# Rescheduling the tail of the expert loop (down-projection, row scaling, scatter waits) and moving one short-attention transpose copy between engines

A Trainium2 kernel in raw Bass, reviewed for correctness before it was run.

## The reference

~~~python
import jax, jax.numpy as jnp
from jax import lax
import numpy as np
D_MODEL = 1024
BATCH = 1
SEQ = 256
DEPTH = 1
DEC_BATCH = 1
DEC_SEQ = 1024
PAST_LEN = 512
GRID_W = 64
HEAD_DIM = 128
N_HEADS = D_MODEL // HEAD_DIM
N_KV_HEADS = N_HEADS // 4
Q_BLOCK = 128
ROPE_THETA = 10000.0
ATTN_W = N_HEADS * HEAD_DIM
KV_W = N_KV_HEADS * HEAD_DIM
POOL_WINDOWS = (2, 4, 8, 16)
POOL_GROUPS = len(POOL_WINDOWS)
POOL_W = D_MODEL // 2
POOL_GC = POOL_W // POOL_GROUPS
IN_W = ATTN_W + 2 * KV_W + POOL_W + 2 * D_MODEL
N_EXP_GROUPS = 4
EXP_PER_GROUP = 4
N_EXPERTS = N_EXP_GROUPS * EXP_PER_GROUP
TOP_K = 2
D_EXPERT = 256
EPS = 1e-6
kernel_name = "hybrid_diffusion_prefix_gqa_pool_hiermoe_step"
def rms_norm(x, g):
    xf = x.astype(jnp.float32)
    y = xf * lax.rsqrt(jnp.mean(xf * xf, axis=-1, keepdims=True) + EPS)
    return (y * g.astype(jnp.float32)).astype(x.dtype)
def axial_rope_tables(n_tokens):
    rows = n_tokens // GRID_W
    t = jnp.arange(rows * GRID_W)
    row = (t // GRID_W).astype(jnp.float32)
    col = (t % GRID_W).astype(jnp.float32)
    nf = HEAD_DIM // 4
    freq = ROPE_THETA ** (-jnp.arange(nf, dtype=jnp.float32) / nf)
    ang = jnp.concatenate([row[:, None] * freq, col[:, None] * freq], axis=-1)
    return jnp.cos(ang), jnp.sin(ang)
def apply_axial_rope(x, cos, sin):
    xf = x.astype(jnp.float32)
    half = HEAD_DIM // 2
    nf = half // 2
    c = cos[None, :, None, :]
    s = sin[None, :, None, :]
    def rot(xh, ch, sh):
        x1, x2 = xh[..., :nf], xh[..., nf:]
        return jnp.concatenate([x1 * ch - x2 * sh, x2 * ch + x1 * sh], axis=-1)
    xr = rot(xf[..., :half], c[..., :nf], s[..., :nf])
    xc = rot(xf[..., half:], c[..., nf:], s[..., nf:])
    return jnp.concatenate([xr, xc], axis=-1).astype(x.dtype)
def block_attention(q, k, v):
    b, lq = q.shape[0], q.shape[1]
    nb = lq // Q_BLOCK
    grp = N_HEADS // N_KV_HEADS
    qb = q.reshape(b, nb, Q_BLOCK, N_KV_HEADS, grp, HEAD_DIM).transpose(1, 0, 2, 3, 4, 5)
    scale = HEAD_DIM ** -0.5
    def one_block(qi):
        s = jnp.einsum('bqkgd,bskd->bkgqs', qi, k).astype(jnp.float32) * scale
        p = jax.nn.softmax(s, axis=-1).astype(v.dtype)
        return jnp.einsum('bkgqs,bskd->bqkgd', p, v)
    o = lax.map(one_block, qb)
    return o.transpose(1, 0, 2, 3, 4, 5).reshape(b, lq, ATTN_W)
def multiscale_pool(xp, w_pool, pool_scale):
    b, l, _ = xp.shape
    xf = xp.astype(jnp.float32)
    cs = jnp.concatenate([jnp.zeros((b, 1, POOL_W), jnp.float32), jnp.cumsum(xf, axis=1)], axis=1)
    t = jnp.arange(l)
    outs = []
    for gi, w in enumerate(POOL_WINDOWS):
        lo = jnp.clip(t - w // 2, 0, l)
        hi = jnp.clip(t + w // 2, 0, l)
        sl = slice(gi * POOL_GC, (gi + 1) * POOL_GC)
        csg = cs[:, :, sl]
        s = jnp.take(csg, hi, axis=1) - jnp.take(csg, lo, axis=1)
        cnt = (hi - lo).astype(jnp.float32)[None, :, None]
        outs.append(s / cnt - xf[:, :, sl])
    d = jnp.stack(outs, axis=2).astype(xp.dtype)
    y = jnp.einsum('blgc,gce->blge', d, w_pool).reshape(b, l, POOL_W)
    return y * pool_scale
def hierarchical_moe(h, w_rg, w_re, w_g, w_u, w_d):
    b, l, d = h.shape
    x = h.reshape(b * l, d)
    xf = x.astype(jnp.float32)
    g_logits = xf @ w_rg.astype(jnp.float32)
    p_group = jax.nn.softmax(g_logits, axis=-1)
    g_sel = jnp.argmax(g_logits, axis=-1)
    p_sel = jnp.take_along_axis(p_group, g_sel[:, None], axis=-1)
    e_logits = (xf @ w_re.astype(jnp.float32)).reshape(-1, N_EXP_GROUPS, EXP_PER_GROUP)
    e_in = jnp.take_along_axis(e_logits, g_sel[:, None, None], axis=1)[:, 0]
    top_v, top_i = lax.top_k(e_in, TOP_K)
    w_top = jax.nn.softmax(top_v, axis=-1) * p_sel
    eid = g_sel[:, None] * EXP_PER_GROUP + top_i
    gate = jnp.sum(jax.nn.one_hot(eid, N_EXPERTS, dtype=jnp.float32) * w_top[..., None], axis=1)
    hid = jax.nn.silu(jnp.einsum('td,edf->tef', x, w_g)) * jnp.einsum('td,edf->tef', x, w_u)
    hid = hid * gate[:, :, None].astype(hid.dtype)
    y = jnp.einsum('tef,efd->td', hid, w_d)
    return y.reshape(b, l, d)
def trunk_layer(x, cvec, rope, ctx_kv, lp):
    b, l, _ = x.shape
    mod = jnp.einsum('bd,de->be', jax.nn.silu(cvec), lp['w_ada']) + lp['b_ada']
    sh1, sc1, gt1, sh2, sc2, gt2 = jnp.split(mod[:, None, :], 6, axis=-1)
    h = rms_norm(x, lp['norm1_g']) * (1 + sc1) + sh1
    proj = h @ lp['w_in']
    cuts = [ATTN_W, ATTN_W + KV_W, ATTN_W + 2 * KV_W, ATTN_W + 2 * KV_W + POOL_W,
            ATTN_W + 2 * KV_W + POOL_W + D_MODEL]
    q, k, v, xp, ga, gb = jnp.split(proj, cuts, axis=-1)
    q = rms_norm(q.reshape(b, l, N_HEADS, HEAD_DIM), lp['q_norm_g'])
    k = rms_norm(k.reshape(b, l, N_KV_HEADS, HEAD_DIM), lp['k_norm_g'])
    v = v.reshape(b, l, N_KV_HEADS, HEAD_DIM)
    k_ctx_out, v_ctx_out = k, v
    if rope is not None:
        q = apply_axial_rope(q, rope[0], rope[1])
        k = apply_axial_rope(k, rope[0], rope[1])
    if ctx_kv is not None:
        k_all = jnp.concatenate([ctx_kv[0].astype(k.dtype), k], axis=1)
        v_all = jnp.concatenate([ctx_kv[1].astype(v.dtype), v], axis=1)
    else:
        k_all, v_all = k, v
    attn = block_attention(q, k_all, v_all)
    pool = multiscale_pool(xp, lp['w_pool'], lp['pool_scale'])
    merged = jax.nn.sigmoid(ga) * (attn @ lp['w_branch_a']) + jax.nn.sigmoid(gb) * (pool @ lp['w_branch_b'])
    x = x + gt1 * (merged @ lp['w_out'])
    h2 = rms_norm(x, lp['norm2_g']) * (1 + sc2) + sh2
    x = x + gt2 * hierarchical_moe(h2, lp['w_router_group'], lp['w_router_expert'],
                                   lp['w_exp_gate'], lp['w_exp_up'], lp['w_exp_down'])
    return x, k_ctx_out, v_ctx_out
def setup_inputs(seed: int = 0) -> dict:
    key = jax.random.key(seed)
    ks = jax.random.split(key, 26)
    f32 = jnp.float32
    nrm = lambda k, shape, s: jax.random.normal(k, shape, f32) * s
    return {
        'x_prompt': nrm(ks[0], (BATCH, SEQ, D_MODEL), 1.0),
        'x_sample': nrm(ks[1], (DEC_BATCH, DEC_SEQ, D_MODEL), 1.0),
        'cache_k': nrm(ks[2], (DEC_BATCH, DEPTH, PAST_LEN, N_KV_HEADS, HEAD_DIM), 1.0),
        'cache_v': nrm(ks[3], (DEC_BATCH, DEPTH, PAST_LEN, N_KV_HEADS, HEAD_DIM), 1.0),
        'c': nrm(ks[4], (DEC_BATCH, D_MODEL), 1.0),
        'c_ctx': nrm(ks[5], (D_MODEL,), 1.0),
        'norm1_g': 1.0 + nrm(ks[6], (DEPTH, D_MODEL), 0.02),
        'norm2_g': 1.0 + nrm(ks[7], (DEPTH, D_MODEL), 0.02),
        'w_ada': nrm(ks[8], (DEPTH, D_MODEL, 6 * D_MODEL), 0.5 * D_MODEL ** -0.5),
        'b_ada': nrm(ks[9], (DEPTH, 6 * D_MODEL), 0.02),
        'w_in': nrm(ks[10], (DEPTH, D_MODEL, IN_W), D_MODEL ** -0.5),
        'q_norm_g': 1.0 + nrm(ks[11], (DEPTH, HEAD_DIM), 0.02),
        'k_norm_g': 1.0 + nrm(ks[12], (DEPTH, HEAD_DIM), 0.02),
        'w_pool': nrm(ks[13], (DEPTH, POOL_GROUPS, POOL_GC, POOL_GC), POOL_GC ** -0.5),
        'pool_scale': 1.0 + nrm(ks[14], (DEPTH, POOL_W), 0.02),
        'w_branch_a': nrm(ks[15], (DEPTH, ATTN_W, D_MODEL), ATTN_W ** -0.5),
        'w_branch_b': nrm(ks[16], (DEPTH, POOL_W, D_MODEL), POOL_W ** -0.5),
        'w_out': nrm(ks[17], (DEPTH, D_MODEL, D_MODEL), D_MODEL ** -0.5),
        'w_router_group': nrm(ks[18], (DEPTH, D_MODEL, N_EXP_GROUPS), D_MODEL ** -0.5),
        'w_router_expert': nrm(ks[19], (DEPTH, D_MODEL, N_EXPERTS), D_MODEL ** -0.5),
        'w_exp_gate': nrm(ks[20], (DEPTH, N_EXPERTS, D_MODEL, D_EXPERT), D_MODEL ** -0.5),
        'w_exp_up': nrm(ks[21], (DEPTH, N_EXPERTS, D_MODEL, D_EXPERT), D_MODEL ** -0.5),
        'w_exp_down': nrm(ks[22], (DEPTH, N_EXPERTS, D_EXPERT, D_MODEL), D_EXPERT ** -0.5),
        'final_norm_g': 1.0 + nrm(ks[23], (D_MODEL,), 0.02),
    }
def reference(x_prompt, x_sample, cache_k, cache_v, c, c_ctx, norm1_g, norm2_g, w_ada, b_ada, w_in,
              q_norm_g, k_norm_g, w_pool, pool_scale, w_branch_a, w_branch_b, w_out,
              w_router_group, w_router_expert, w_exp_gate, w_exp_up, w_exp_down, final_norm_g):
    rope = axial_rope_tables(x_sample.shape[1])
    cvec_ctx = jnp.broadcast_to(c_ctx[None, :], (x_prompt.shape[0], D_MODEL))
    xp, xs = x_prompt, x_sample
    new_k, new_v = [], []
    for i in range(DEPTH):
        lp = {
            'norm1_g': norm1_g[i], 'norm2_g': norm2_g[i], 'w_ada': w_ada[i], 'b_ada': b_ada[i],
            'w_in': w_in[i], 'q_norm_g': q_norm_g[i], 'k_norm_g': k_norm_g[i],
            'w_pool': w_pool[i], 'pool_scale': pool_scale[i], 'w_branch_a': w_branch_a[i],
            'w_branch_b': w_branch_b[i], 'w_out': w_out[i], 'w_router_group': w_router_group[i],
            'w_router_expert': w_router_expert[i], 'w_exp_gate': w_exp_gate[i],
            'w_exp_up': w_exp_up[i], 'w_exp_down': w_exp_down[i],
        }
        xp, kc, vc = trunk_layer(xp, cvec_ctx, None, None, lp)
        new_k.append(kc)
        new_v.append(vc)
        xs, _, _ = trunk_layer(xs, c, rope, (cache_k[:, i], cache_v[:, i]), lp)
    y_prompt = rms_norm(xp, final_norm_g)
    y_sample = rms_norm(xs, final_norm_g)
    new_cache_k = jnp.stack(new_k, axis=1)
    new_cache_v = jnp.stack(new_v, axis=1)
    return (y_prompt, y_sample, new_cache_k, new_cache_v)
_drawn_inputs = setup_inputs
def setup_inputs(seed=0):
    import zlib
    import numpy as np
    out = dict(_drawn_inputs(seed))
    spreads = {}
    factors = {'cache_k': 8.0,
     'cache_v': 8.0,
     'norm1_g': 2.887,
     'norm2_g': 5.567,
     'q_norm_g': 8.0,
     'k_norm_g': 3.092,
     'pool_scale': 8.0,
     'final_norm_g': 2.902}
    for name, (base, spread) in spreads.items():
        noise = np.random.default_rng([zlib.crc32(name.encode()), seed]).standard_normal(out[name].shape)
        drawn = base * np.exp(spread * noise) if base else spread * noise
        out[name] = __import__('jax').numpy.asarray(drawn.astype(out[name].dtype))
    for name, factor in factors.items():
        out[name] = (out[name] * factor).astype(out[name].dtype)
    return out
~~~

## The kernel before

This version passed the check below.

Parts that the change does not touch are left out, as marked.

~~~python
from collections import namedtuple
from contextlib import ExitStack
import numpy as np
import concourse.bass as bass
from concourse import mybir
ALU = mybir.AluOpType
ACT = mybir.ActivationFunctionType
AX = mybir.AxisListType
F32 = mybir.dt.float32
F32R = mybir.dt.float32r
I32 = mybir.dt.int32
P = 128
D = 1024
CTX, LAT, PAST = 256, 1024, 512
TOK = CTX + LAT
TILES = TOK // P
CTX_TILES = CTX // P
KC = D // P
HEADS, KV, HD = 8, 2, 128
GRP = HEADS // KV
KEYS = TOK + PAST
KEY_TILES = KEYS // P
LAT_KEYS = LAT + PAST
EG, EPG, NE, FE = 4, 4, 16, 256
NR = EG + NE
EPS = 1e-6
GRID_W, THETA = 64, 10000.0
PAIR = 2 * P
QUAD = 32
N_ADA = 6 * D // PAIR
GROUPS = [(0, 512), (512, 512), (1024, 256)]
STREAMS = [(0, CTX), (CTX, LAT)]
PADW = 8
XPW = 4 * PADW + TOK
XSEG = [(PADW, 0, CTX), (3 * PADW + CTX, CTX, LAT)]
HALF = TILES // 2
HOME, T = 2, 108
FILLS = -(-TOK // T)
HOMES = HOME * NE
WHOLE = float(3 << 22)
SPARE = max(min(k * -(-(TOK - HOME * T) // T), (2 * TOK - (HOME * T - T + 1) * k) // T) for k in range(1, NE + 1))
SLOTS = HOMES + SPARE
# ... lines 43 to 55 left out
def build(nc, io, last_block=99):
    with ExitStack() as ctx:
# ... lines 58 to 61 left out
        passed = nc.alloc_semaphore("passed")
        def sem(name):
            early.append(nc.alloc_semaphore(name))
            return early[-1]
        KB = 1024
        RA, RHL, RKV, RW, RS, RC = 0, 40 * KB, 120 * KB, 176 * KB, 200 * KB, 205 * KB
        psum = ctx.enter_context(nc.psum_tensor("psum", [P, 4096], F32))
# ... lines 69 to 153 left out
        XP_PAIRS, GATE_PAIRS, Q_PAIRS = 2, 7, 4
        G0, Q0, K0, V0, L0 = 2, 9, 13, 14, 15
        N_PAIRS = 16
# ... lines 157 to 159 left out
        AUX = (3072, 3584)
        ROWS_AT = AUX[0]
        SCALE = HD ** -0.5
        SHORTS = 4
        SHORT_PV = 1024
        def turned_at(z, c):
            return par_sets[z == 0] + 512 * c
        FIRST = (0, 4, 1, 5, 2, 6, 3, 7)
        X_BUFS = 3
        Q_PARTS = ((2, 6, 8), (3, 8, 10), (0, 0, 3), (1, 3, 6))
# ... lines 170 to 173 left out
        with nc.Block() as block:
# ... lines 175 to 259 left out
            def _(pe):
# ... lines 261 to 422 left out
                def short_turn(z):
# ... lines 424 to 429 left out
                    else:
                        pe.wait_ge(s["s_out_a"], z)
                        pe.wait_ge(s["s_out_d"], z)
                    for c in range(2):
                        for h in range(GRP):
                            o = turned_at(z, c) + h * P
                            mm = pe.transpose(psum[:, o:o + P], sprob[:, h, c * P:(c + 1) * P], ident[:])
                        mm.then_inc(s["s_turned"], 1)
                def short_value(z):
                    if z == 0:
# ... lines 440 to 451 left out
                pe.wait_ge(s["s_out_a"], 1)
                pe.wait_ge(s["s_out_d"], 1)
                project(L0, 1, hooks={1: both((short_score, 2), (short_turn, 1)), 2: both((short_value, 0)), 3: both((short_value, 1)),
                                      4: both((short_score, 3), (short_turn, 2)), 6: both((short_value, 2), (short_turn, 3))},
                        inside=both((short_value, 3)))
            @block.scalar
            def _(act):
# ... lines 459 to 577 left out
                def short_exp(z):
                    act.wait_ge(s["s_neg_max"], z + 1)
                    act.wait_ge(s["s_turned"], 2 * z)
                    for g in range(GRP):
                        nc.scalar.activation(sprob[:, g, :], psum[:, AUX[0] + CTX * g:AUX[0] + CTX * (g + 1)], ACT.Exp,
                                             bias=short_nmax[:, g:g + 1], scale=q_tab[:, z % 2, z // 2, 0, g:g + 1], accum_out=short_sum[:, g:g + 1]).then_inc(s["s_exped"], 1)
                def short_turned(z):
                    act.wait_ge(s["s_turned"], 2 * z + 1)
                    if z < 2:
                        act.wait_ge(s["v_ps"], 3 * z + 3)
                        act.wait_ge(s[f"vout{z}"], 16)
                    else:
                        act.wait_ge(s["s_pv"], z - 1)
                    nc.scalar.copy(sprobT[z % 2][0][:], psum[:, turned_at(z, 0):turned_at(z, 0) + 512]).then_inc(s["s_out_a"], 1)
                def short_values(z):
                    act.wait_ge(s["s_pv"], z + 1)
                    nc.scalar.copy(qT[:, z // 2 * GRP:(z // 2 + 1) * GRP, z % 2 * P:(z % 2 + 1) * P],
                                   psum[:, SHORT_PV:SHORT_PV + 512].rearrange("p (h n) -> p h n", n=P)).then_inc(s["s_pv_out"], 1)
                k_high(0)
                split(L0, 0)
                v_rows(0)
                k_high(1)
                act.wait_ge(s["ck_in"], 16)
                nc.scalar.copy(kT_hi[:, :, TOK:KEYS], kc_raw[:]).then_inc(s["cache_hi"], 1)
                split(L0, 1)
                v_rows(1)
                act.wait_ge(s["q_fin"], HEADS)
# ... lines 605 to 608 left out
                v_out(4)
                short_turned(0)
                short_exp(1)
                act.wait_ge(s["mm0"], L0 + 1)
                nc.scalar.activation(gst_late[0][:], psum[:, par_sets[0]:par_sets[0] + TOK], ACT.Sigmoid).then_inc(s["late_raw"], 1)
                short_exp(2)
                short_turned(1)
                short_values(0)
                short_values(1)
                short_exp(3)
                short_turned(2)
                short_values(2)
                short_turned(3)
                short_values(3)
            @block.gpsimd
# ... lines 624 to 669 left out
            def _(dve):
# ... lines 671 to 849 left out
                own.step(nc.vector.tensor_scalar(q_neg, q_scale, -1.0, None, ALU.mult))
                def short_low(z):
                    dve.wait_ge(s["s_scored"], z + 1)
                    dve.wait_ge(s["s_exped"], GRP * z)
                    own.step(nc.vector.reduce_max(short_max_[:], psum[:, AUX[0]:AUX[0] + GRP * CTX].rearrange("p (g k) -> p g k", k=CTX), AX.X))
                    nc.vector.tensor_tensor(short_nmax[:], short_max_[:], q_tab[:, z % 2, z // 2, 1, :], ALU.mult).then_inc(s["s_neg_max"], 1)
                def short_norm(z):
                    dve.wait_ge(s["s_exped"], GRP * (z + 1))
                    own.step(nc.vector.reciprocal(short_inv[:], short_sum[:]))
                    nc.vector.tensor_tensor(sprob[:], sprob[:], short_inv[:].unsqueeze(2).broadcast_to([P, GRP, CTX]), ALU.mult).then_inc(s["s_normed"], 1)
                def short_turned(z):
                    dve.wait_ge(s["s_turned"], 2 * z + 2)
                    if z < 2:
                        dve.wait_ge(s["v_ps"], 3 * z + 3)
                        dve.wait_ge(s[f"vout{z}"], 16)
                    else:
                        dve.wait_ge(s["s_pv"], z - 1)
                    nc.vector.tensor_copy(sprobT[z % 2][1][:], psum[:, turned_at(z, 1):turned_at(z, 1) + 512]).then_inc(s["s_out_d"], 1)
                def v_out(n):
                    dve.wait_ge(s["v_ps"], n + 1)
                    nc.vector.tensor_copy(*v_chunk(n)).then_inc(s["v_out_d"], 1)
                dve.wait_ge(s["q_fin"], HEADS)
                dve.wait_ge(s["k_lo"], 2)
                v_out(1)
                short_low(0)
                v_out(3)
                v_out(5)
                short_norm(0)
                for z in range(SHORTS):
                    if z < SHORTS - 1:
                        short_low(z + 1)
                    short_turned(z)
                    if z < SHORTS - 1:
                        short_norm(z + 1)
        if last_block == 1:
            return dict(vals=vals, qT=qT, kT_hi=kT_hi, kT_lo=kT_lo, mods=mods)
        nc.clear_and_free_semaphores(early)
        nc.all_engine_barrier()
        pool_hi = at("pool_hi", [P, 4, TOK], F32R, RKV)
        pool_lo = at("pool_lo", [P, 4, TOK], F32R, RKV + 20 * KB)
        pool_raw = [at(f"pool_raw{k}", [P, TOK], F32, o) for k, o in enumerate((RS, RW + 16 * KB, RHL + 10 * KB, RHL + 15 * KB))]
        mrow = [at(f"mrow{m}", [P, P], F32, RKV + 52 * KB + 512 * m) for m in range(2)]
        wb_hi = [at(f"wb_hi{q}", [P, 4, P], F32R, RW + 4 * q * KB) for q in range(4)]
        wb_raw = [at(f"wb_raw{q}", [P, 4, P], F32, RW + (4 * q + 2) * KB) for q in range(4)]
        wb_lo = [at(f"wb_lo{q}", [P, 4, P], F32R, RW + (4 * q + 2) * KB) for q in range(4)]
        A_AT = (RW + 16 * KB, RW + 8 * KB)
# ... lines 896 to 900 left out
        WO_AT = [RKV + (32 + 4 * k) * KB for k in range(6)] + [RW, RW + 4 * KB]
# ... lines 902 to 908 left out
        h2 = [at(f"h2_{j}", [P, D], F32, RHL + (64 + 4 * j) * KB) for j in range(2)]
        gt2_row = [at(f"gt2_row{q}", [P, KC, P], F32, o) for q, o in enumerate((RA + 16 * KB, RHL + 8 * KB))]
        gt2_lat = gt2_row[1][:].rearrange("p k n -> p (k n)")
        gate_w = [at(f"gate_w{j}", [P, D], F32, RHL + (12 + 4 * j) * KB) for j in range(2)]
# ... lines 913 to 927 left out
        GB_IN, WO_IN = 16, 32
        X_IN = [48] * KC + [16] * (TILES - KC)
        Y_IN = [n + 16 for n in X_IN]
        loaded = [sem(f"b3_loaded{k}") for k in range(6)]
        row_in = {(n, q): loaded[2 * i + q] for i, n in enumerate(("m2", "sh2", "gt1")) for q in range(2)}
        POOL_IN = 16
        ROW_IN = {"m2": 32, "sh2": 32, "gt1": 16}
        ROW_AT = {"gt1": 2 * KC, "sh2": 3 * KC, "gt2": 5 * KC, "m2": 6 * KC}
# ... lines 936 to 946 left out
        TP, PV, SPREAD = 2048, 3584, 1536
# ... lines 948 to 992 left out
        EARLY = TILES - 3
        PARTS = [(0, EARLY), (EARLY, TILES)]
# ... lines 995 to 1058 left out
        gu_hi = [at(f"gu_hi{q}", [P, 2, KC, 2 * P], F32R, RKV + 16 * q * KB) for q in range(2)]
        dn_hi = [at(f"dn_hi{q}", [P, 2, D], F32R, RKV + (32 + 8 * q) * KB) for q in range(2)]
        dn_raw = [at(f"dn_raw{q}", [P, 2, D], F32, RKV + (48 + 8 * q) * KB) for q in range(2)]
        dn_lo = [at(f"dn_lo{q}", [P, 2, D], F32R, RKV + (48 + 8 * q) * KB) for q in range(2)]
        xg = [at(f"xg{j}", [P, D], F32, RA + (32 + 4 * j) * KB) for j in range(2)]
        xT = [at(f"xT{q}", [P, KC, 4 * T], F32R, (RW + 8 * KB, RHL + 60 * KB)[q]) for q in range(2)]
# ... lines 1065 to 1067 left out
        sig, hid = ([at(f"{n}{c}", [P, 2 * T], F32, RHL + o * KB + 896 * c) for c in range(2)] for n, o in (("sig", 52), ("hid", 54)))
        hid_hi = [at(f"hid_hi{q}", [P, 2, 2 * T], F32R, (RS + 2 * KB, RHL + 78 * KB)[q]) for q in range(2)]
        hid_lo = [at(f"hid_lo{q}", [P, 2, 2 * T], F32R, (RW + 22 * KB, RS)[q]) for q in range(2)]
        x_s = at("x_s", [P, KC, T], F32, RW + 8 * KB)
        sig_s, hid_s = (at(n, [P, 2, P], F32, RHL + o * KB) for n, o in (("sig_s", 48), ("hid_s", 49)))
# ... lines 1073 to 1077 left out
        XT_PS, GU_PS, HT_PS, Y_PS = 2048, ((0, 512), (1024, 1536)), 1024, 3072
        def at_start(e, r):
            return isinstance(e, int) and e < 2 and r
        def turned_at(o):
            return psum[:, o:o + 1024].rearrange("p (b n) -> p b n", n=512)[:, :, 0:4 * T].rearrange("p b (k t) -> p b k t", t=T)
        x_turned = turned_at(XT_PS)
        for n in ("pool_c xg0 xg1 turned x_hi x_lo gu_in00 gu_in01 gu_in10 gu_in11 dn_in0 dn_in1 gu_hi gu_lo dn_hi dn_lo "
                  "gu gu_x gu_s prod sig hid hid_hi hid_lo down gate_in gate_w y y_st0 y_st1").split():
            s["e_" + n] = sem("b5_" + n)
        for n in "rows final all".split():
            s["f_" + n] = sem("b6_" + n)
        for n in "pool_c in turned xT gu sig hid_s hid hid_turned hidT gate_w down y y_st".split():
            s["o_" + n] = sem("b5b_" + n)
        def products(c):
            return psum[:, GU_PS[c][0]:GU_PS[c][0] + 1024].rearrange("p (h n) -> p h n", n=512)
        def over_experts(eng, step, own=None, per=0):
            step(0, 0)
            step(1, 1)
            with eng.Fori(0, NE // 2 - 2) as i:
                if own:
                    own.enter(i, 2 * per)
                for q in range(2):
                    step(2 * i + q + 2, q)
                if own:
                    own.leave(NE // 2 - 2)
            step(NE - 2, 0)
            step(NE - 1, 1)
        def last_rows(e, r):
            return not more(e, 1) and r == 1
        def later(e, n):
            return not isinstance(e, int) or e >= n
        def more(e, n):
            return not isinstance(e, int) or e + n < NE
        LG, SHIFT, COUNTS, IDS, WEIGHTS = 3072, 3584, 512, 3840, 1536
        RANKS = (3584, 0)
        IDS_S = 1024
        TURN = 2048
        def if_spare(eng, body):
            n = eng.value_load(n_spare[0:1, 0:1], min_val=0, max_val=SPARE)
            with eng.If(n > 0):
                body()
        y = [at(f"y_{t}", [P, D], F32, RKV + 4 * t * KB) for t in range(TILES)]
        def total(t):
            return x1[:, t, :] if t < CTX_TILES else y[t][:]
        LOADED = (0, 2, 1, 3) + tuple(range(4, TILES))
        ENDED = ((2, 4), (0, 2), (4, 7), (7, TILES))
# ... lines 1124 to 1128 left out
        with nc.Block() as block:
            @block.sync
            def _(sp):
# ... lines 1132 to 1236 left out
                def load_dn(e, q):
                    sp.wait_ge(s["e_down"], 2 * e - 2)
                    sp.dma_start(dn_raw[q][:], w_dn[bass.ds(e, 1)].rearrange("o p k n -> p (o k) n")).then_inc(s[f"e_dn_in{q}"], 16)
                def step(e, q):
                    if more(e, 2):
                        load_gu(e + 2, q, 0)
                        load_gu(e + 2, q, 1)
                    if later(e, 1) and more(e, 1):
                        load_dn(e + 1, 1 - q)
                sp.wait_ge(s["r_rows"], 5)
                for q in range(2):
                    sp.dma_start(dn_raw[q][:], w_dn[q:q + 1].rearrange("o p k n -> p (o k) n")).then_inc(s[f"e_dn_in{q}"], 16)
                over_experts(sp, step)
                sp.wait_ge(s["e_gu"], 2 * NE)
                sp.dma_start(gt2_row[0][:], row_of("gt2", 0)).then_inc(s["f_rows"], 16)
                sp.dma_start(final_g[:], io["final_g"].broadcast_to([P, D])).then_inc(s["f_final"], 16)
                sp.wait_ge(s["f_all"], 1)
                for t in LOADED:
                    sp.dma_start(y[t][:], io["y_sum"][t * P:(t + 1) * P, :]).then_inc(landed[t], 16)
                for n, t in enumerate(ended):
                    sp.wait_ge(s["f_normed"], n + 1)
                    sp.dma_start(io["y"][t * P:(t + 1) * P, :], total(t)).then_inc(s["f_st"], 16)
                sp.wait_ge(s["f_st"], 16 * TILES)
            @block.gpsimd
            def _(pool):
                def split(x, w=None):
                    if not isinstance(x.u, int) or x.u > 1:
                        pool.wait_ge(s["a_scored"], 12 * x.u - 12)
                    if w:
                        pool.wait_ge(s["a_t_lo1"], uses(w, 1) + 1)
# ... lines 1267 to 1276 left out
                def step(w, x, n, second=False):
                    if n is not None:
                        split(n, w)
                def merge_weights():
# ... lines 1281 to 1294 left out
                def add_y(e, r):
                    pool.wait_ge(s["e_y"], 2 * e + r + 1)
                    rows, places = yst_last if last_rows(e, r) else yst[r], out_ids[0:T, 2 * e + r:2 * e + r + 1]
                    pass_wait(pool)
                    nc.gpsimd.indirect_dma_start(io["y_sum"], bass.IndirectOffsetOnAxis(places, 0), rows[0:T, :], None,
                                                 bounds_check=TOK - 1, oob_is_err=False, compute_op=ALU.add).then_inc(s["e_xg1" if last_rows(e, r) else f"e_y_st{r}"], 16)
                def step(e, q):
                    if more(e, 2):
                        load_x(e + 2, 0)
                        load_x(e + 2, 1)
                    if later(e, 1):
                        add_y(e - 1, 0)
                        add_y(e - 1, 1)
                pool.wait_ge(s["a_fill"], 16 * TILES)
                pool.wait_ge(s["r_rows"], 4)
                load_x(1, 0)
                load_x(1, 1)
                for e in range(NE):
                    step(e, e % 2)
                add_y(NE - 1, 0)
                add_y(NE - 1, 1)
                n_left = pool.value_load(n_spare[0:1, 0:1], min_val=0, max_val=SPARE)
                pool.wait_ge(s["e_y_st0"], 16 * NE)
                pool.wait_ge(s["e_y_st1"], 16 * (NE - 1))
                pool.wait_ge(s["e_xg1"], 16 * (NE + 1))
                own = Tally(pool, s["o_pool_c"])
                def body():
                    pool.wait_ge(s["e_down"], 2 * NE)
                    nc.gpsimd.dma_start(route[:], io["route"]).then_inc(s["o_in"], 16)
                    pool.wait_ge(s["r_rows"], 6)
                    with pool.Fori(0, SPARE) as i:
                        own.enter(i, 3)
                        pass_wait(pool)
                        own.step(nc.gpsimd.tensor_copy(x_row[0][0:T, :], ids[0:T, bass.ds(i + HOMES, 1)]))
                        own.step(nc.gpsimd.tensor_copy(x_row[1][:], wrow[:, bass.ds(i, 1)]))
                        for dst, rows, index in ((xg[0][0:T, :], io["h2d"], x_row[0][0:T, :]),
                                                 (gu_raw[0][:].rearrange("p c k n -> p (c k n)"), io["w_gu"], x_row[1][:]),
                                                 (dn_raw[0][:].rearrange("p k n -> p (k n)"), io["w_dn"], x_row[1][:])):
                            pass_wait(pool)
                            nc.gpsimd.indirect_dma_start(dst, None, rows, bass.IndirectOffsetOnAxis(index, 0)).then_inc(s["o_in"], 16)
# ... lines 1335 to 1345 left out
            def _(pe):
                def head(x, g):
                    if g == 0 and not first_unit(x):
                        pe.wait_ge(s["a_q_lo_r"], x.u)
                        pe.wait_ge(s["a_q_row"], x.u)
                    if not first_unit(x):
                        if g == 1:
                            pe.wait_ge(s["a_row"], x.u)
                        pe.wait_ge(s["a_exped"], 4 * x.u + g - 1)
                    elif g == 1:
                        pe.wait_ge(s["c_gate1"], 1)
                    elif g:
                        pe.wait_ge(s["a_exped"], g - 1)
                    for b in range(3):
                        if b == 1 and not first_unit(x):
                            pe.wait_ge(s["a_exped"], 4 * x.u + g)
                        o = scores_at(x, g) + keys_at(g, b)
# ... lines 1363 to 1567 left out
                def turn(e, r):
                    pe.wait_ge(s[f"e_xg{r}"], 16 * e + 16)
                    if at_start(e, 1):
                        if e:
                            pe.wait_ge(s["e_x_lo"], r + 1)
                        elif r:
                            pe.wait_ge(s["r_rows"], 3)
                    else:
                        pe.wait_ge(s["e_x_lo"], 2 * e + r)
                    dst = turned_at(Y_PS if at_start(e, r) else XT_PS)
                    for k in range(KC):
                        mm = pe.transpose(dst[:, k // 4, k % 4, :], xg[r][0:T, k * P:(k + 1) * P], ident[0:T, 0:T])
                    mm.then_inc(s["e_turned"], 1)
                def gate_up(e, q, c):
                    pe.wait_ge(s["e_gu_hi"], 2 * e + c + 1)
                    pe.wait_ge(s["e_x_hi"], 2 * e + 2)
                    pe.wait_ge(s["e_x_lo"], 2 * e + 2)
                    if later(e, 1):
                        pe.wait_ge(s["e_gu_s"], 2 * e + c - 1)
                    elif c == 0:
                        pe.wait_ge(s["r_rows"], 4)
                    else:
                        pe.wait_ge(s["r_rows"], 5)
                    for h in range(2):
                        for k in range(KC):
                            pe.matmul(psum[:, GU_PS[c][h]:GU_PS[c][h] + 4 * T], gu_hi[q][:, c, k, h * P:(h + 1) * P], xT[q][:, k, :], start=(k == 0), stop=False)
                    pe.wait_ge(s["e_gu_lo"], 2 * e + c + 1)
                    for h in range(2):
                        for k in range(KC):
                            mm = pe.matmul(psum[:, GU_PS[c][h]:GU_PS[c][h] + 2 * T], gu_lo[q][:, c, k, h * P:(h + 1) * P], xT[q][:, k, 0:2 * T],
                                           start=False, stop=(k == KC - 1))
                    mm.then_inc(s["e_gu"], 1)
                def down(e, q, r):
                    pe.wait_ge(s["e_dn_hi"], e + 1)
                    pe.wait_ge(s["e_dn_lo"], e + 1)
                    o = Y_PS if more(e, 1) else (Y_PS, 0)[r]
                    if later(e, 1) and o:
                        pe.wait_ge(s["e_y"], 2 * e + r)
                    elif r and o:
                        pe.wait_ge(s["e_y"], 1)
                    for c in range(2):
                        pe.wait_ge(s["e_hid_hi"], 2 * e + c + 1)
                        pe.wait_ge(s["e_hid_lo"], 2 * e + c + 1)
                        for n, (x, w) in enumerate(((hid_hi, dn_hi), (hid_hi, dn_lo), (hid_lo, dn_hi))):
                            for h in range(2):
                                mm = pe.matmul(psum[0:T, o + 512 * h:o + 512 * (h + 1)], x[q][:, c, r * T:(r + 1) * T], w[q][:, c, 512 * h:512 * (h + 1)],
                                               start=(n == 0 and c == 0), stop=(n == 2 and c == 1))
                    mm.then_inc(s["e_down"], 1)
                def step(e, q):
                    if later(e, 2) and more(e, 1):
                        turn(e + 1, 0)
                    gate_up(e, q, 0)
                    if not later(e, 2):
                        turn(e + 1, 0)
                    if later(e, 1):
                        down(e - 1, 1 - q, 0)
                    if more(e, 1):
                        turn(e + 1, 1)
                    gate_up(e, q, 1)
                    if later(e, 1):
                        down(e - 1, 1 - q, 1)
                slot_weights(0)
                turn(0, 0)
                turn(0, 1)
                slot_weights(1)
                over_experts(pe, step)
                down(NE - 1, 1, 0)
                down(NE - 1, 1, 1)
                def body():
                    pe.wait_ge(s["r_onehot"], 5)
                    pe.wait_ge(s["e_y"], 2 * NE)
                    for c in range(2 * TILES):
                        mm = pe.matmul(psum[0:T, IDS_S:IDS_S + SPARE], hotB[:, c, :], hotT_s[:, c, :], start=(c == 0), stop=(c == 2 * TILES - 1))
                    for c in range(2 * TILES):
                        mm = pe.matmul(psum[0:T, WEIGHTS:WEIGHTS + 2 * SPARE], hotB[:, c, :], hotW_s[:, c, :, :].rearrange("p n s -> p (n s)"),
                                       start=(c == 0), stop=(c == 2 * TILES - 1))
                    mm.then_inc(s["r_ids_ps"], 1)
                    with pe.Fori(0, SPARE) as i:
                        pe.wait_ge(s["o_in"], 48 * i + 64)
                        for k in range(KC):
# ... lines 1648 to 1659 left out
                        for h in range(2):
                            for c in range(2):
                                mm = pe.matmul(psum[0:T, Y_PS + 512 * h:Y_PS + 512 * (h + 1)], hidT_s[:, c, :], dn_raw[0][:, c, 512 * h:512 * (h + 1)],
                                               start=(c == 0), stop=(c == 1))
                        mm.then_inc(s["o_down"], 1)
                if_spare(pe, body)
            @block.scalar
            def _(act):
                def head(x, g):
                    if g == 0 and (not isinstance(x.u, int) or x.u > 1):
                        for b in range(3):
                            act.wait_ge(s[f"a_turned{b}"], 4 * x.u - 4)
# ... lines 1672 to 1783 left out
                def x_high(e, q, r):
# ... lines 1785 to 1787 left out
                    nc.scalar.copy(xT[q][:, :, r * T:(r + 1) * T].rearrange("p (b k) t -> p b k t", b=2),
                                   turned_at(Y_PS if at_start(e, r) else XT_PS)).then_inc(s["e_x_hi"], 1)
                def gu_high(e, q, c):
                    act.wait_ge(s[f"e_gu_in{q}{c}"], 8 * (e - q) + 16)
                    nc.scalar.copy(gu_hi[q][:, c], gu_raw[q][:, c]).then_inc(s["e_gu_hi"], 1)
                def dn_high(e, q):
                    act.wait_ge(s[f"e_dn_in{q}"], 8 * (e - q) + 16)
                    nc.scalar.copy(dn_hi[q][:], dn_raw[q][:]).then_inc(s["e_dn_hi"], 1)
                def from_low(e, c):
                    act.wait_ge(s["e_gu"], 2 * e + c + 1)
                    if later(e, 1):
                        act.wait_ge(s["e_gu_s"], 2 * e + c - 1)
                    nc.scalar.copy(gu_x[c][:], products(c)[:, :, 2 * T:4 * T]).then_inc(s["e_gu_x"], 1)
                def sigmoid(e, c):
                    act.wait_ge(s["e_gu_s"], 2 * e + c + 1)
                    if later(e, 1):
                        act.wait_ge(s["e_hid"], 2 * e + c - 1)
                    nc.scalar.activation(sig[c][:], gu_s[c][:, 0, :], ACT.Sigmoid).then_inc(s["e_sig"], 1)
                def hidden_high(e, q, c):
                    act.wait_ge(s["e_hid"], 2 * e + c + 1)
                    if later(e, 2):
                        act.wait_ge(s["e_down"], 2 * e - 2)
                    nc.scalar.copy(hid_hi[q][:, c, :], hid[c][:]).then_inc(s["e_hid_hi"], 1)
                def gate_weights(e, r):
                    if not later(e, 1) and r == 0:
                        act.wait_ge(s["e_gate_in"], 16)
                        act.wait_ge(s["r_rows"], 5)
                    if later(e, 1):
                        act.wait_ge(s["e_y"], 2 * e + r - 1)
                    i = bass.ds(2 * e + r, 1)
                    nc.scalar.activation(gate_w[r][0:T, :], gt2_lat[0:T, :], ACT.Identity, bias=w_ctx[0:T, i], scale=w_lat[0:T, i]).then_inc(s["e_gate_w"], 1)
                def step(e, q):
                    if later(e, 1) and more(e, 1):
                        x_high(e + 1, 1 - q, 0)
                    if more(e, 1):
                        gu_high(e + 1, 1 - q, 0)
                    if later(e, 1):
                        gate_weights(e - 1, 0)
                    from_low(e, 0)
                    if not later(e, 1):
                        x_high(1, 1, 0)
                        x_high(1, 1, 1)
                    sigmoid(e, 0)
                    hidden_high(e, q, 0)
                    if later(e, 1) and more(e, 1):
                        x_high(e + 1, 1 - q, 1)
                    if more(e, 1):
                        gu_high(e + 1, 1 - q, 1)
                    dn_high(e, q)
                    if later(e, 1):
                        gate_weights(e - 1, 1)
                    from_low(e, 1)
                    sigmoid(e, 1)
                    hidden_high(e, q, 1)
                x_high(0, 0, 0)
                x_high(0, 0, 1)
                over_experts(act, step)
                gate_weights(NE - 1, 0)
                gate_weights(NE - 1, 1)
                def body():
                    act.wait_ge(s["r_rows"], 6)
                    act.wait_ge(s["e_y"], 2 * NE)
                    with act.Fori(0, SPARE) as i:
                        gate = psum[0:T, 0:2 * FE].rearrange("p (c h n) -> p c h n", c=2, h=2)[:, :, 0, :]
# ... lines 1852 to 1862 left out
                nc.scalar.activation(rt[:, 0:1], eps[:], ACT.Sqrt)
                for n, (a, b) in enumerate(ENDED):
                    for u in range(a, b):
                        if u < CTX_TILES:
# ... lines 1867 to 1876 left out
            def _(dve):
# ... lines 1878 to 2169 left out
                def x_low(e, q, r):
                    dve.wait_ge(s["e_x_hi"], 2 * e + r + 1)
                    hi, lo = (xT[q][:, :, (r + d) * T:(r + d + 1) * T].rearrange("p (b k) t -> p b k t", b=2) for d in (0, 2))
                    tt(lo, turned_at(Y_PS if at_start(e, r) else XT_PS), hi, ALU.subtract).then_inc(s["e_x_lo"], 1)
                def gu_low(e, q, c):
                    dve.wait_ge(s["e_gu_hi"], 2 * e + c + 1)
                    tt(gu_lo[q][:, c], gu_raw[q][:, c], gu_hi[q][:, c], ALU.subtract).then_inc(s["e_gu_lo"], 1)
                def dn_low(e, q):
                    dve.wait_ge(s["e_dn_hi"], e + 1)
                    tt(dn_lo[q][:], dn_raw[q][:], dn_hi[q][:], ALU.subtract).then_inc(s["e_dn_lo"], 1)
                def hidden(e, c):
                    dve.wait_ge(s["e_gu_x"], 2 * e + c + 1)
                    if later(e, 1):
                        dve.wait_ge(s["e_hid"], 2 * e + c - 1)
                    tt(gu_s[c][:], products(c)[:, :, 0:2 * T], gu_x[c][:], ALU.add).then_inc(s["e_gu_s"], 1)
# ... lines 2185 to 2187 left out
                    dve.wait_ge(s["e_prod"], 2 * e + c + 1)
                    if later(e, 1):
                        dve.wait_ge(s["e_hid_lo"], 2 * e + c - 1)
                    tt(hid[c][:], gu_s[c][:, 1, :], sig[c][:], ALU.mult).then_inc(s["e_hid"], 1)
                def hidden_low(e, q, c):
                    dve.wait_ge(s["e_hid_hi"], 2 * e + c + 1)
                    tt(hid_lo[q][:, c, :], hid[c][:], hid_hi[q][:, c, :], ALU.subtract).then_inc(s["e_hid_lo"], 1)
                def y_out(e, r):
                    dve.wait_ge(s["e_gate_w"], 2 * e + r + 1)
                    dve.wait_ge(s["e_down"], 2 * e + r + 1)
                    if later(e, 1) and not last_rows(e, r):
                        dve.wait_ge(s[f"e_y_st{r}"], 16 * e)
                    o = Y_PS if more(e, 1) else (Y_PS, 0)[r]
                    tt((yst_last if last_rows(e, r) else yst[r])[0:T, :], psum[0:T, o:o + D], gate_w[r][0:T, :], ALU.mult).then_inc(s["e_y"], 1)
                def step(e, q):
                    if later(e, 1) and more(e, 1):
                        x_low(e + 1, 1 - q, 0)
                    if more(e, 1):
                        gu_low(e + 1, 1 - q, 0)
                    if not later(e, 1):
                        x_low(1, 1, 0)
                        x_low(1, 1, 1)
                    hidden(e, 0)
                    hidden_low(e, q, 0)
                    if later(e, 1):
                        y_out(e - 1, 0)
                    if later(e, 1) and more(e, 1):
                        x_low(e + 1, 1 - q, 1)
                    if more(e, 1):
                        gu_low(e + 1, 1 - q, 1)
                    else:
                        dn_low(e, q)
                    hidden(e, 1)
                    hidden_low(e, q, 1)
                    if later(e, 1):
                        y_out(e - 1, 1)
                    if more(e, 1):
                        dn_low(e, q)
                gu_low(0, 0, 0)
                x_low(0, 0, 0)
                x_low(0, 0, 1)
                slot_table()
                gu_low(0, 0, 1)
                over_experts(dve, step)
                y_out(NE - 1, 0)
                y_out(NE - 1, 1)
                def body():
                    dve.wait_ge(s["e_down"], 2 * NE)
                    dve.wait_ge(s["o_in"], 16)
                    own.step(tt(starts[:], ends[:], n_tiles[:], ALU.subtract))
# ... lines 2238 to 2279 left out
                    with dve.Fori(0, SPARE) as i:
# ... lines 2281 to 2286 left out
                        dve.wait_ge(s["o_gate_w"], i + 1)
                        nc.vector.tensor_tensor(yst[0][0:T, :], psum[0:T, Y_PS:Y_PS + D], gate_w[0][0:T, :], ALU.mult).then_inc(s["o_y"], 1)
                if_spare(dve, body)
                own = Tally(dve, s["f_dve_c"])
# ... lines 2291 to 2317 left out
ROUTE_TABLES = [("desc", EG), ("before", P), ("tile0", FILLS), ("upto", NE * NE), ("home", NE), ("slot", SLOTS), ("token", TILES),
                ("col", P), ("row", 1), ("trash", SLOTS)]
ROUTE_W = sum(w for _, w in ROUTE_TABLES)
# ... lines 2321 to 2378 left out
def kernel(**inputs):
# ... lines 2380 to 2386 left out
    io = {name: nc.dram_tensor("in_" + name, a.shape, f32, kind="ExternalInput").ap() for name, a in arrays.items()}
    for name, shape in (("y", (TOK, D)), ("out_k", (KV, HD, CTX)), ("out_v", (KV, HD, CTX))):
        io[name] = nc.dram_tensor(name, shape, f32, kind="ExternalOutput").ap()
    for name, shape in (("gates", (2 * KC, P, TOK)), ("poolT", (4, P, TOK)), ("rows", (14 * KC, P)), ("csd", (2, D)), ("h2d", (TOK, D)), ("y_sum", (TOK, D))):
        io[name] = nc.dram_tensor(name, shape, f32).ap()
# ... lines 2392 to 2396 left out
~~~

## The change

The change shortens the critical path in two places. In the short attention, ScalarE takes over VectorE's share of the first turned-probability copy, so the last projection can start sooner. At the end of the expert loop, the second half of expert 14's down-projection gets its own PSUM banks and moves ahead of the last gate/up matmuls. The last expert's two halves are interleaved by hidden chunk. The waits for the scatter-adds move from GpSimd's common path to the spare-slot body and to the queue that reads the sums back.

~~~diff
--- before.py
+++ after.py
@@ -588,8 +588,11 @@
                         act.wait_ge(s[f"vout{z}"], 16)
                     else:
                         act.wait_ge(s["s_pv"], z - 1)
                     nc.scalar.copy(sprobT[z % 2][0][:], psum[:, turned_at(z, 0):turned_at(z, 0) + 512]).then_inc(s["s_out_a"], 1)
+                    if z == 0:
+                        act.wait_ge(s["s_turned"], 2)
+                        nc.scalar.copy(sprobT[0][1][:], psum[:, turned_at(0, 1):turned_at(0, 1) + 512]).then_inc(s["s_out_d"], 1)
                 def short_values(z):
                     act.wait_ge(s["s_pv"], z + 1)
                     nc.scalar.copy(qT[:, z // 2 * GRP:(z // 2 + 1) * GRP, z % 2 * P:(z % 2 + 1) * P],
                                    psum[:, SHORT_PV:SHORT_PV + 512].rearrange("p (h n) -> p h n", n=P)).then_inc(s["s_pv_out"], 1)
@@ -858,9 +861,9 @@
                     own.step(nc.vector.reciprocal(short_inv[:], short_sum[:]))
                     nc.vector.tensor_tensor(sprob[:], sprob[:], short_inv[:].unsqueeze(2).broadcast_to([P, GRP, CTX]), ALU.mult).then_inc(s["s_normed"], 1)
                 def short_turned(z):
                     dve.wait_ge(s["s_turned"], 2 * z + 2)
-                    if z < 2:
+                    if z == 1:
                         dve.wait_ge(s["v_ps"], 3 * z + 3)
                         dve.wait_ge(s[f"vout{z}"], 16)
                     else:
                         dve.wait_ge(s["s_pv"], z - 1)
@@ -877,9 +880,10 @@
                 short_norm(0)
                 for z in range(SHORTS):
                     if z < SHORTS - 1:
                         short_low(z + 1)
-                    short_turned(z)
+                    if z:
+                        short_turned(z)
                     if z < SHORTS - 1:
                         short_norm(z + 1)
         if last_block == 1:
             return dict(vals=vals, qT=qT, kT_hi=kT_hi, kT_lo=kT_lo, mods=mods)
@@ -1103,8 +1107,12 @@
             step(NE - 2, 0)
             step(NE - 1, 1)
         def last_rows(e, r):
             return not more(e, 1) and r == 1
+        def y_at(e, r):
+            if isinstance(e, int) and e == NE - 2 and r:
+                return XT_PS
+            return 0 if last_rows(e, r) else Y_PS
         def later(e, n):
             return not isinstance(e, int) or e >= n
         def more(e, n):
             return not isinstance(e, int) or e + n < NE
@@ -1250,8 +1258,11 @@
                 sp.wait_ge(s["e_gu"], 2 * NE)
                 sp.dma_start(gt2_row[0][:], row_of("gt2", 0)).then_inc(s["f_rows"], 16)
                 sp.dma_start(final_g[:], io["final_g"].broadcast_to([P, D])).then_inc(s["f_final"], 16)
                 sp.wait_ge(s["f_all"], 1)
+                sp.wait_ge(s["e_y_st0"], 16 * NE)
+                sp.wait_ge(s["e_y_st1"], 16 * (NE - 1))
+                sp.wait_ge(s["e_xg1"], 16 * (NE + 1))
                 for t in LOADED:
                     sp.dma_start(y[t][:], io["y_sum"][t * P:(t + 1) * P, :]).then_inc(landed[t], 16)
                 for n, t in enumerate(ended):
                     sp.wait_ge(s["f_normed"], n + 1)
@@ -1313,14 +1324,13 @@
                     step(e, e % 2)
                 add_y(NE - 1, 0)
                 add_y(NE - 1, 1)
                 n_left = pool.value_load(n_spare[0:1, 0:1], min_val=0, max_val=SPARE)
-                pool.wait_ge(s["e_y_st0"], 16 * NE)
-                pool.wait_ge(s["e_y_st1"], 16 * (NE - 1))
-                pool.wait_ge(s["e_xg1"], 16 * (NE + 1))
                 own = Tally(pool, s["o_pool_c"])
                 def body():
-                    pool.wait_ge(s["e_down"], 2 * NE)
+                    pool.wait_ge(s["e_y_st0"], 16 * NE)
+                    pool.wait_ge(s["e_y_st1"], 16 * (NE - 1))
+                    pool.wait_ge(s["e_xg1"], 16 * (NE + 1))
                     nc.gpsimd.dma_start(route[:], io["route"]).then_inc(s["o_in"], 16)
                     pool.wait_ge(s["r_rows"], 6)
                     with pool.Fori(0, SPARE) as i:
                         own.enter(i, 3)
@@ -1596,24 +1606,37 @@
                         for k in range(KC):
                             mm = pe.matmul(psum[:, GU_PS[c][h]:GU_PS[c][h] + 2 * T], gu_lo[q][:, c, k, h * P:(h + 1) * P], xT[q][:, k, 0:2 * T],
                                            start=False, stop=(k == KC - 1))
                     mm.then_inc(s["e_gu"], 1)
+                def down_half(e, q, r, c):
+                    pe.wait_ge(s["e_hid_hi"], 2 * e + c + 1)
+                    pe.wait_ge(s["e_hid_lo"], 2 * e + c + 1)
+                    o = y_at(e, r)
+                    for n, (x, w) in enumerate(((hid_hi, dn_hi), (hid_hi, dn_lo), (hid_lo, dn_hi))):
+                        for h in range(2):
+                            mm = pe.matmul(psum[0:T, o + 512 * h:o + 512 * (h + 1)], x[q][:, c, r * T:(r + 1) * T], w[q][:, c, 512 * h:512 * (h + 1)],
+                                           start=(n == 0 and c == 0), stop=(n == 2 and c == 1))
+                    return mm
                 def down(e, q, r):
                     pe.wait_ge(s["e_dn_hi"], e + 1)
                     pe.wait_ge(s["e_dn_lo"], e + 1)
-                    o = Y_PS if more(e, 1) else (Y_PS, 0)[r]
-                    if later(e, 1) and o:
-                        pe.wait_ge(s["e_y"], 2 * e + r)
-                    elif r and o:
-                        pe.wait_ge(s["e_y"], 1)
+                    if y_at(e, r) == Y_PS:
+                        if later(e, 1):
+                            pe.wait_ge(s["e_y"], 2 * e + r)
+                        elif r:
+                            pe.wait_ge(s["e_y"], 1)
                     for c in range(2):
-                        pe.wait_ge(s["e_hid_hi"], 2 * e + c + 1)
-                        pe.wait_ge(s["e_hid_lo"], 2 * e + c + 1)
-                        for n, (x, w) in enumerate(((hid_hi, dn_hi), (hid_hi, dn_lo), (hid_lo, dn_hi))):
-                            for h in range(2):
-                                mm = pe.matmul(psum[0:T, o + 512 * h:o + 512 * (h + 1)], x[q][:, c, r * T:(r + 1) * T], w[q][:, c, 512 * h:512 * (h + 1)],
-                                               start=(n == 0 and c == 0), stop=(n == 2 and c == 1))
+                        mm = down_half(e, q, r, c)
                     mm.then_inc(s["e_down"], 1)
+                def last_down(e, q):
+                    pe.wait_ge(s["e_dn_hi"], e + 1)
+                    pe.wait_ge(s["e_dn_lo"], e + 1)
+                    pe.wait_ge(s["e_y"], 2 * e - 1)
+                    for c in range(2):
+                        for r in range(2):
+                            mm = down_half(e, q, r, c)
+                            if c:
+                                mm.then_inc(s["e_down"], 1)
                 def step(e, q):
                     if later(e, 2) and more(e, 1):
                         turn(e + 1, 0)
                     gate_up(e, q, 0)
@@ -1622,18 +1645,19 @@
                     if later(e, 1):
                         down(e - 1, 1 - q, 0)
                     if more(e, 1):
                         turn(e + 1, 1)
+                    else:
+                        down(e - 1, 1 - q, 1)
                     gate_up(e, q, 1)
-                    if later(e, 1):
+                    if later(e, 1) and more(e, 1):
                         down(e - 1, 1 - q, 1)
                 slot_weights(0)
                 turn(0, 0)
                 turn(0, 1)
                 slot_weights(1)
                 over_experts(pe, step)
-                down(NE - 1, 1, 0)
-                down(NE - 1, 1, 1)
+                last_down(NE - 1, 1)
                 def body():
                     pe.wait_ge(s["r_onehot"], 5)
                     pe.wait_ge(s["e_y"], 2 * NE)
                     for c in range(2 * TILES):
@@ -1832,10 +1856,12 @@
                     if later(e, 1) and more(e, 1):
                         x_high(e + 1, 1 - q, 1)
                     if more(e, 1):
                         gu_high(e + 1, 1 - q, 1)
+                    if not more(e, 1):
+                        gate_weights(e - 1, 1)
                     dn_high(e, q)
-                    if later(e, 1):
+                    if later(e, 1) and more(e, 1):
                         gate_weights(e - 1, 1)
                     from_low(e, 1)
                     sigmoid(e, 1)
                     hidden_high(e, q, 1)
@@ -2196,9 +2222,9 @@
                     dve.wait_ge(s["e_gate_w"], 2 * e + r + 1)
                     dve.wait_ge(s["e_down"], 2 * e + r + 1)
                     if later(e, 1) and not last_rows(e, r):
                         dve.wait_ge(s[f"e_y_st{r}"], 16 * e)
-                    o = Y_PS if more(e, 1) else (Y_PS, 0)[r]
+                    o = y_at(e, r)
                     tt((yst_last if last_rows(e, r) else yst[r])[0:T, :], psum[0:T, o:o + D], gate_w[r][0:T, :], ALU.mult).then_inc(s["e_y"], 1)
                 def step(e, q):
                     if later(e, 1) and more(e, 1):
                         x_low(e + 1, 1 - q, 0)
@@ -2215,12 +2241,13 @@
                         x_low(e + 1, 1 - q, 1)
                     if more(e, 1):
                         gu_low(e + 1, 1 - q, 1)
                     else:
+                        y_out(e - 1, 1)
                         dn_low(e, q)
                     hidden(e, 1)
                     hidden_low(e, q, 1)
-                    if later(e, 1):
+                    if later(e, 1) and more(e, 1):
                         y_out(e - 1, 1)
                     if more(e, 1):
                         dn_low(e, q)
                 gu_low(0, 0, 0)
~~~

## The check

The check is the build for the chip, then a run in the instruction-level simulator with its race detector on. The run must end, and the outputs must be finite and agree with the reference within bounds. The ways it can end:

A. it passes
B. a data race: two accesses to the same memory (SBUF, PSUM or DRAM) that nothing orders, a PSUM bank conflict among them
C. a semaphore race: a wait that different increments can meet, or an increment or clear that is not ordered with a wait and can change what the wait sees
D. deadlock or hang: instructions wait on each other for ever, whether the build finds the cycle, the simulator stops, or the run times out
E. NaN or inf turns up in an output or on the way
F. wrong values: finite, but they differ from the reference by more than the check allows
G. a read of memory that was never written or still holds another tile's data, or an access out of bounds
H. the build refuses the kernel: no space, an operand or instruction that the hardware rules do not allow, or a check of the builder such as low-precision accumulation
I. the chip stops the program with an error

## The review, before the run

**`s_out_d`, now fed by two engines.** ScalarE makes the first increment, after `act.wait_ge(s["s_turned"], 2)`. VectorE makes increments 2 to 4. VectorE's copy for z=1 waits for `s_turned` 4. PE raises that only after `pe.wait_ge(s["s_out_d"], z)` with z=1, so ScalarE's increment always comes first. `project(L0, 1, ...)` still waits for both counts before reusing the banks.

**`sprobT[0][1]`.** ScalarE has already waited for `v_ps` 3 and `vout0` when it writes this half. VectorE rewrites it at z=2 after `s_pv` 1, which follows PE's read and therefore ScalarE's write and the `vout0` wait. PE turns both halves without a wait between them, so the wait for `s_turned` 2 adds no cycle.

**What VectorE loses by skipping z=0.** `short_norm(1)` rewrites `sprob` and `short_inv`. It waits for `s_exped` 8, and `short_exp(1)` waited for `s_turned` 2, which follows `s_normed` 1. Both are safe.

**Banks 4 and 5 (`XT_PS`) for expert 14, r=1.** The last users are `x_high(15)` and `x_low(15)`. `gate_up(15, 1, 0)` waits for `e_x_hi` 32 and `e_x_lo` 32 before `down(14, 0, 1)` is issued. `turn(15, 1)` lies in step 14. The next possible user, the spare body, waits for `e_y` 32. Writer and reader both take the address from `y_at`. Loop expressions are not ints, so they get `Y_PS`.

**`last_down`.**
- `e_y` ≥ 29 means `y_out(14, 0)` has left banks 6 and 7. `y_out(14, 1)` reads banks 4 and 5, so 30 is not needed.
- r=1 writes banks 0 and 1 after `e_hid_hi` 31. That follows `e_hid` 31, `e_sig`, `e_gu_s` 31 and `e_gu_x` 31, so both readers of `products(0)` are done.
- The open groups sit in separate banks, each with one `start` and one `stop`. The order of sums per output is unchanged.
- `e_down` goes 31 for r=0 and 32 for r=1, as `y_out` expects.

**Counts in step 15.** `e_down` gets 29 and 30 from expert 14; `down(14, 0, 1)` is issued once because the late call now needs `more(e, 1)`. `gate_weights(14, 1)` is likewise issued once and gives `e_gate_w` 30. It waits for `e_y` 28, raised at the end of VectorE's step 14.

**Deadlock in step 15.** VectorE runs `hidden(15,0)`, `y_out(14,0)`, `y_out(14,1)`, `dn_low(15)`, `hidden(15,1)`. `y_out(14,1)` needs `e_down` 30, which PE gives before `gate_up(15,1,1)`. It needs `e_gate_w` 30, which ScalarE gives before `dn_high`. It needs `e_y_st1` 224, from `add_y(13,1)`. `last_down` needs `e_dn_lo` 16 and `e_y` 29, both before or independent of `hidden(15,1)`. No cycle was found.

**Staging rows.** `yst[1]` is guarded by `e_y_st1` 224. `yst_last` is written only after `e_down` 32, as before.

**Scatter waits.** SP now waits for `e_y_st0` 256, `e_y_st1` 240 and `e_xg1` 272 before it reads `y_sum`. These are full totals: 16 loads plus one scatter on `e_xg1`. Loading `y[t]` over `gu_hi` and `dn_hi` is safe, because GpSimd passed `e_y` 32 before reaching `f_all`. Inside the spare body the same three waits precede the `route` load, and the dropped `e_down` wait is implied by `e_y` 32.

**Scatter-adds against each other.** `add_y(14,1)` and `add_y(15,0)` have no semaphore between them in the shown code. The same was true before, and that version passed.

**Numerics and shapes.** No operand shape, dtype or accumulation order changes.

**Least trust.** The omitted GpSimd lines that raise `f_all`, and the omitted final ScalarE and VectorE code. If either used `f_all` directly as proof that the scatters had landed, ordering would be lost. The visible consumer is SP, which has its own waits.

Chances: A 88%, B 5%, C 2%, D 2%, E 0.5%, F 1%, G 0.5%, H 0.8%, I 0.2%.

Forecast: A

## The result

The version passed the check. It also gave the right result on a Trainium2 chip.

## Which parts matter

Each of these was run through the same check:

- the change without its part at lines 592 to 862 (from `def short_values(z):`) of the kernel before: deadlocked ("DeadlockException: Deadlock detected! / simulate(): machine quiescent with 9 timeline(s) still parked — deadlock: /   core 0 I-2182: parked on SemWait { wait: SyncWait { sync_type: semaphore, id: 190, ant_name: Some("b1_s_out_d"), wait_mode: sem_ge_imm, wait_value: Some(1), wait_reg: None }, receive_overhead_ns: 12 }")

## Why

The change passed the check and gave the right result on the chip. Only one part was tested by leaving it out; the other explanations below come from the printed lines.

**The moved copy.** The part left out adds ScalarE's copy into `sprobT[0][1]` and turns `if z < 2:` into `if z == 1:`. The skip `if z:` in VectorE's loop stayed. Nobody then made the first increment of `s_out_d`, and the run deadlocked on `b1_s_out_d` with wait value 1.

In PE's code, the first such wait to run among the printed lines is `pe.wait_ge(s["s_out_d"], 1)`, ahead of `project(L0, 1, ...)`. `short_turn(1)` runs later, as a hook of that call. VectorE's first remaining `short_turned` is z=1, which waits for `s_turned` 4. PE raises 4 only in `short_turn(1)`. So PE waits for VectorE, and VectorE waits for work behind PE's wait. That PE's wait is the parked instruction is read from the code; the message names no engine.

With the copy present, ScalarE supplies count 1. VectorE's z=1 copy cannot come first, because `short_turn(1)` is a hook of the `project(L0, 1, ...)` call, and PE waits for `s_out_d` 1 ahead of that call. `sprob` stays safe because `short_exp(1)` waits for `s_turned` 2 before rewriting it.

**Expert 14's second half.** `y_at` gives `XT_PS`, 2048, which is banks 4 and 5. Their previous readers are `x_high` and `x_low` for expert 15. `gate_up(15, 1, 0)` has already waited for `e_x_hi` 32 and `e_x_lo` 32. Had `y_out` kept the old expression, it would have read banks 6 and 7 while the product lay in 4 and 5 (not run).

**Counts in step 15.** `down(14, 0, 1)` moved ahead of `gate_up(15, 1, 1)`, and the old call gained `more(e, 1)`. Without that guard `e_down` would reach 31 from a repeated product. `y_out(15, 0)`, which waits for 31, could then read before `last_down` had finished (not run).

**`last_down`.** For r=0, `e_y` 29 means `y_out(14, 0)` has left banks 6 and 7. For r=1, banks 0 and 1 are free once `e_hid_hi` reaches 31, since that follows `hidden(15, 0)`, and so the copy `from_low(15, 0)` too. The two rows interleave open accumulation groups, but each row and each 512-column half has its own bank. The Trainium skill's PSUM page says a second opening matmul in the same bank and quadrant clears the first group's written bits, so sharing a bank would have lost partial sums.

**Scatter waits.** SP now waits for `e_y_st0` 256, `e_y_st1` 240 and `e_xg1` 272 before reading `y_sum`. Every home scatter must land to reach these totals. They also imply `e_y` 32 and hence `e_down` 32, so PE no longer reads `gu_hi` or `dn_hi` when `y[t]` overwrites them.

**Not settled.** The lines that raise `f_all` are left out. No run shows whether the spare body was entered, so its moved waits may not have been exercised. No run left out the SP waits, the `XT_PS` placement or `last_down`.

## On a chip

The chip run was right, but no number of runs is given, and the change shifts when the scatter-adds into `y_sum` start. The Trainium skill's DMA page says an accumulating DMA can lose an addition when another access of the same bytes is in flight; in the printed lines `add_y(14, 1)` and `add_y(15, 0)` have no completion wait between them, and `pass_wait` is left out.

## The review in hindsight

The forecast was right. The step that decided the riskiest place was counting `s_out_d` across two engines: ScalarE makes increment 1, and VectorE's z=1 copy needs `s_turned` 4, which comes after PE's wait for that increment. The printed wait that shows this stands ahead of `project(L0, 1, ...)`; the review cited the one inside `short_turn`, whose branch condition is left out. The run with the copy left out confirms that this increment is indispensable, for it deadlocks at wait value 1.

Another step also rests on weaker ground than it needed. For `y[t]` over `gu_hi` and `dn_hi` the review argued that "GpSimd passed `e_y` 32 before reaching `f_all`", though the line raising `f_all` is not printed. SP's own added wait for `e_xg1` 272 closes it: that total includes `add_y(15, 1)`, which waits for `e_y` 32.

The review also left unsaid that the moved waits in the spare body matter only if that body runs, which depends on the routing.

## What to carry to other kernels

When a copy moves to another engine, move its semaphore increment with it and check who supplies each count; here, skipping the old producer without adding the new one deadlocked at count 1. When a second engine joins a semaphore, show that no wait can be met by the wrong engine's increment. When accumulation groups in the same quadrants are interleaved and each has its own opening matmul, give each open group its own PSUM bank, because an opening matmul clears the written bits of its whole bank in the quadrants it writes.
